# A change to a kernel

A Trainium2 kernel in Tile. Each change is traced through the code before it is run; then its result is given, and at the end why.

## The inputs

From the reference program:

~~~python
D_MODEL = 1024
BATCH = 1
SEQ = 512
DEPTH = 1
HEAD_DIM = 64
D_MIX = D_MODEL
GDN_HEADS = (D_MIX // 2) // HEAD_DIM
GDN_WIDTH = GDN_HEADS * HEAD_DIM
SWA_Q_HEADS = (D_MIX - GDN_WIDTH) // HEAD_DIM
SWA_KV_HEADS = 2
SWA_GROUP = SWA_Q_HEADS // SWA_KV_HEADS
SWA_WIDTH = SWA_Q_HEADS * HEAD_DIM
SWA_KV_WIDTH = SWA_KV_HEADS * HEAD_DIM
WINDOW = 128
CONV_WIDTH = 4
CHUNK = 64
D_FF = ((8 * D_MODEL // 3 + 255) // 256) * 256
PROJ_WIDTH = 4 * GDN_WIDTH + 2 * GDN_HEADS + SWA_WIDTH + 2 * SWA_KV_WIDTH
EPS = 1e-6
N_META = 16
N_BRANCH = 4
POOL_WINDOWS = (2, 4, 8, 16)
POOL_GROUP = 64
POOL_W = POOL_GROUP * 4
MLA_HEADS = 8
QK_NOPE = 64
QK_ROPE = 32
V_DIM = 64
Q_RANK = 256
KV_RANK = 128
ROPE_THETA = 10000.0
MLA_W = MLA_HEADS * V_DIM
Q_BLOCK = 128
CONF_W = 256
CONF_K = 31
SC_W = 256
SC_K = 3
IN_W = sum(IN_SPLITS)
_drawn_inputs = setup_inputs
def setup_inputs(seed=0):
    out = dict(first_inputs(seed))
    for name, value in second_inputs(seed + 1).items():
        if name != "x":
            out[name + "_2"] = value
    return out
def setup_inputs(seed=0):
    import zlib
    import numpy as np
    out = dict(_drawn_inputs(seed))
    spreads = {}
    factors = {'q_norm_w': 3.929,
     'k_norm_w': 4.373,
     'gate_bias_2': 8.0,
     'pool_scale_2': 19.297,
     'q_norm_g_2': 8.0,
     'kv_norm_g_2': 8.0,
     'conf_dw_b_2': 6.435,
     'conf_ln_g_2': 23.499,
     'conf_ln_b_2': 50.204,
     'sinks': 4.001}
    for name, (base, spread) in spreads.items():
        noise = np.random.default_rng([zlib.crc32(name.encode()), seed]).standard_normal(out[name].shape)
        drawn = base * np.exp(spread * noise) if base else spread * noise
        out[name] = __import__('jax').numpy.asarray(drawn.astype(out[name].dtype))
    for name, factor in factors.items():
        out[name] = (out[name] * factor).astype(out[name].dtype)
    return out
~~~

## The kernel

This version passes the check below. Parts that the changes do not touch are left out, as marked.

~~~python
from contextlib import ExitStack
import numpy as np
import concourse.bass as bass
import concourse.tile as tile
from concourse import mybir
F32 = mybir.dt.float32
F32R = mybir.dt.float32r
I32 = mybir.dt.int32
AF = mybir.ActivationFunctionType
ALU = mybir.AluOpType
AX = mybir.AxisListType
PSUM = bass.MemoryType.PSUM
P = 128
T = 512
D = 1024
KD = 8
NB = 4
NOSYNC = mybir.DependencyInfo(mybir.DependencyClass.NoSync, mybir.DependencyReason.DATA)
# ... lines 19 to 26 stand in the diff
OUT_AT = ("qkT", "Kt", "Z", "kT", "Vt", "Z")
FFN_W_AT = (0, 1, 5, 7)
STAT_AT = (2, 4)
HEADS_AT = (1, 2, 3, 5, 8, 11, 13, 15)
# ... lines 31 to 34 left out
Z2 = ("ckv", "cq", "ga", "a", "pv", "sc", "sx", "bg", "pg", "cg", "sg", "mg", "gl")
# ... lines 36 to 47 left out
for _n, _w in (("ident", 128), ("negq", 128), ("tri", 128), ("negm", 128), ("lev", 128), ("dist", 256),
# ... lines 49 to 73 left out
def _rope():
    inv = (1.0 / (10000.0 ** (np.arange(0, 32, 2, dtype=np.float32) / np.float32(32)))).astype(np.float32)
# ... lines 76 to 86 left out
def _pack(inp):
    f = {k: np.asarray(v) for k, v in inp.items()}
    def tiles(w, cols=None):
# ... lines 90 to 104 left out
    order = []
# ... lines 106 to 122 left out
    cs = lambda o, n: [r(o + P * i, o + P * i + P) for i in range(n)]
# ... lines 124 to 151 left out
    def put(n, m):
        v[:, VEC[n]:VEC[n] + m.shape[1]] = m
    put("c", cols(f["c"][0]))
    put("b_ada", cols(f["b_ada"][0]))
    put("norm1", cols(f["norm1_w"][0]))
    put("norm2", cols(f["norm2_w"][0]))
    put("pre", cols(f["pre_norm_g_2"][0]))
    cw = f["conv_w"][0][:, 0, :].reshape(4, 12, P)
    put("conv", cw.transpose(2, 1, 0).reshape(P, 48))
    two = lambda u: np.concatenate([u, u])[:, None]
    put("gdnw", two(f["gdn_norm_w"][0]))
    put("qw", two(f["q_norm_w"][0]))
    put("kw", two(f["k_norm_w"][0]))
    put("gbias", cols(f["gate_bias_2"][0]))
    put("pscale", cols(f["pool_scale_2"][0]))
    put("qg", cols(f["q_norm_g_2"][0]))
    put("kvg", cols(f["kv_norm_g_2"][0]))
    put("cdw", f["conf_dw_w_2"][0].reshape(31, 2, P).transpose(2, 1, 0).reshape(P, 62))
    put("cdb", cols(f["conf_dw_b_2"][0]))
    put("lng", cols(f["conf_ln_g_2"][0]))
    put("lnb", cols(f["conf_ln_b_2"][0]))
    put("scw", f["sc_dw_w_2"][0].reshape(3, 2, P).transpose(2, 1, 0).reshape(P, 6))
# ... lines 174 to 177 left out
class Halves:
    def __init__(self, a, b):
        self.t = (a, b)
    def __getitem__(self, idx):
        k = idx[1]
# ... lines 183 to 189 stand in the diff
    const = pool("const")
    res = pool("res")
    wp = pool("wp")
    hm = pool("hm")
    st = pool("st")
    ps = pool("ps", space=PSUM)
    banks = {"mm": (0, 1, 2, 3), "g": (4, 5), "sm": (6, 7), "inv": (0, 1, 2), "rec": (4,), "so": (5,),
             "swa": (3, 7), "po": (6,), "out": (0, 1, 2)}
    turns = {}
    def psum(stream="mm"):
        i = turns[stream] = turns.get(stream, -1) + 1
        t = banks[stream][i % len(banks[stream])]
        return ps.tile([P, 512], F32, tag=f"b{t}", name=f"ps_{stream}")
# ... lines 203 to 205 left out
    def xtile(k):
        return res.tile([P, T], F32, name=f"x{k}", tag=f"x{k}")
    xT = [xtile(k) for k in range(KD)]
    S.dma_start(out=vec, in_=A["vec"])
    for k in range(KD):
        nc.sync.dma_start(out=xT[k], in_=A["xT"][k])
# ... lines 212 to 216 left out
    G.memset(ones, 1.0)
    def vc(name, i=0):
        return vec[:, VEC[name] + i:VEC[name] + i + 1]
    def cc(name, w, o=0):
        if CST[name] < NCB:
            return cst[:, CST[name] + o:CST[name] + o + w]
        return csta[:, CST[name] - NCB + o:CST[name] - NCB + o + w]
    ident = cc("ident", P)
    def load_w(ap, split=True, n=8, eng=V, into=None):
        raw = wp.tile([P, 8, P], F32, tag="raw", name="raw", bufs=3)
# ... lines 227 to 230 left out
        S.activation(out=hi[:, 0:n, :], in_=raw[:, 0:n, :], func=AF.Copy)
        eng.tensor_tensor(out=lo[:, 0:n, :], in0=raw[:, 0:n, :], in1=hi[:, 0:n, :].bitcast(F32), op=ALU.subtract)
        return hi, lo
    def split(src, hi, lo, scale=None, eng=V):
        S.activation(out=hi, in_=src, func=AF.Copy, scale=1.0 if scale is None else scale)
# ... lines 236 to 240 left out
        S.activation(out=t, in_=t, func=AF.Copy, scale=s)
    def mm3(dst, w, wk, x, first=True, last=True):
# ... lines 243 to 249 left out
    S.activation(out=ct, in_=c0, func=AF.Tanh, scale=0.5)
    V.scalar_tensor_tensor(out=cact, in0=ct, scalar=1.0, in1=c0, op0=ALU.add, op1=ALU.mult)
    V.tensor_scalar(out=cact, in0=cact, scalar1=0.5, scalar2=None, op0=ALU.mult)
    mod = const.tile([P, 48], F32, name="mod")
    def gemv(how, acc, views, after=None):
        n = acc.shape[1]
        for k, src in enumerate(views):
            c = cact[:, k:k + 1]
            if how == "V":
                if k == 0:
                    ins = V.tensor_scalar(out=acc, in0=src, scalar1=c, scalar2=None, op0=ALU.mult)
                    if after is not None:
                        tc.add_manual_dep(ins.ins, after.ins.name, NOSYNC, reason="order")
# ... lines 263 to 266 left out
            else:
                S.activation(out=src, in_=src, func=AF.Copy, scale=c)
                G.tensor_tensor(out=acc, in0=acc, in1=src, op=ALU.add)
    early = []
    def early_slots():
        for tag, n in (("qkT", 8), ("Z", 8), ("Kt", 1), ("Vt", 1), ("kT", 4), ("qT", 4)):
            if n == 1:
                t = gp.tile([P, 4, T], F32, tag=tag, name="ada")
                early.extend(t[:, i, :] for i in range(4))
            else:
                early.extend(gp.tile([P, T], F32, tag=tag, name="ada", bufs=n) for _ in range(n))
    def ada1_load(k):
        raws = []
        for i in range(4):
            t = early.pop(0)
            nc.sync.dma_start(out=t, in_=A["ada1"][k, i])
            raws.append(t)
        return raws
    def adaln1(k, how, raws, after=None):
        views = [raws[kk // 2][:, kk % 2 * 2 * P:kk % 2 * 2 * P + 2 * P] for kk in range(KD)]
        pt = psum("sm")
        if how == "E":
# ... lines 289 to 292 left out
        else:
            acc = accp.tile([P, T], F32, tag="acc", name="acc", bufs=2)[:, 0:2 * P]
            gemv(how, acc, views, after)
# ... lines 296 to 302 stand in the diff
            raws = ring()
            w = 2 * T // len(raws)
            for n, raw in enumerate(raws):
                nc.sync.dma_start(out=raw, in_=src[:, n * w:(n + 1) * w])
# ... lines 307 to 312 stand in the diff
        c = 16 + 4 * g
        for j in range(4):
# ... lines 315 to 320 stand in the diff
        p_ = t.shape[0]
        yt = st.tile([P, 32], F32, tag="rsy" + sfx, name="rsy", bufs=2)
        zt = st.tile([P, 32], F32, tag="rsz" + sfx, name="rsz", bufs=2)
        y, z = yt[0:p_, 0:w], zt[0:p_, 0:w]
        V.tensor_scalar(out=y.bitcast(I32), in0=t.bitcast(I32), scalar1=1, scalar2=None, op0=ALU.logical_shift_right)
        V.tensor_scalar(out=y.bitcast(I32), in0=y.bitcast(I32), scalar1=-1.0, scalar2=float(0x5F3759DF),
                        op0=ALU.mult, op1=ALU.add)
# ... lines 328 to 331 left out
    def work(w=T):
        return st.tile([P, TM], F32, tag="work", name="work", bufs=4)[:, 0:w]
    def rms_stat(tiles, n, width=T, scratch=work):
        acc = st.tile([P, T], F32, tag="sqacc", name="sqacc")
        S.activation(out=acc[:, 0:width], in_=tiles[0], func=AF.Square)
# ... lines 337 to 341 left out
        pt = psum("sm")
        for b in range(nb):
            w = min(P, width - b * P)
            ins = E.matmul(pt[0:w, b:b + 1], acc[:, b * P:b * P + w], ones[:, 0:1], start=True, stop=True)
        w = min(P, width)
        rs = st.tile([P, NB], F32, tag="rs", name="rs", bufs=2)
        V.tensor_scalar(out=rs[0:w, 0:nb], in0=pt[0:w, 0:nb], scalar1=1.0 / n, scalar2=EPS, op0=ALU.mult, op1=ALU.add)
        rsqrt(rs[0:w, 0:nb], nb)
        return rs, ins
    def rms_spread(rs, width=T):
        bc = psum("g")
        for b in range(-(-width // P)):
            w = min(P, width - b * P)
            ins = E.matmul(bc[:, b * P:b * P + w], rs[0:w, b:b + 1].to_broadcast([w, P]), ident[0:w, 0:w],
                           start=True, stop=True)
        return bc, ins
    def rms_bc(tiles, n, width=T):
# ... lines 359 to 361 left out
        V.scalar_tensor_tensor(out=a, in0=mod[:, sc:sc + 1], scalar=1.0, in1=w, op0=ALU.add, op1=ALU.mult)
        t1 = work()
        V.tensor_tensor(out=t1, in0=xt, in1=bc, op=ALU.mult)
        S.activation(out=t1, in_=t1, func=AF.Identity, scale=a, bias=mod[:, sh:sh + 1])
        split(t1, hh, hl)
    gp = pool("gp")
    gs = pool("gs")
    sw = pool("sw")
    early_slots()
    raws, fw = [], []
    def first_w(i):
        if i == 0:
            raw = wp.tile([P, 8, P], F32, tag="raw", name="raw", bufs=3)[:, :, 0:64]
            nc.sync.dma_start(out=raw, in_=A["gab"])
            w = sw.tile([P, 8, 64], F32R, tag="sc", name="wgab", bufs=2)
# ... lines 377 to 381 left out
        raw = load_w(A["win"][FIRST[i] - 1], split=False)
# ... lines 383 to 413 left out
        for w, pt in zip(fw[1:], fp[1:]):
            mm3(pt, w, [k], [h[k]], first=k == 0, last=k == KD - 1)
    started = dict(zip(FIRST, fp))
    def spare_w(i):
        raw = load_w(A["win"][i - 1], split=False)
        parts = []
        for n in range(2):
            a_, b_ = [gp.tile([P, T], F32R, tag="qkT", name="wfirst", bufs=8) for _ in range(2)]
# ... lines 422 to 429 left out
        pt = psum()
        mm3(pt, w, range(KD), h)
        return pt
    def g2k(tag, bufs=1, dt=F32):
        return gp.tile([P, T], dt, tag=tag, name=tag, bufs=bufs)
# ... lines 435 to 437 left out
    pt = proj(0)
    gab = xtile(0)
    S.activation(out=gab[0:64, :], in_=pt[0:64, :], func=AF.Copy)
    pt = psum("sm")
# ... lines 442 to 446 left out
    S.activation(out=gsum, in_=ptv[:, :, 0:16], func=AF.Copy)
    V.tensor_tensor(out=gsum, in0=ptv[:, :, 32:48], in1=gsum, op=ALU.add)
    b8 = lambda ap: ap.rearrange("p (b h) -> p b h", b=NB)
    r8 = lambda ap: ap.rearrange("p (o h) -> p o h", o=1).to_broadcast([P, NB, 8])
    xa, mn, ea, z, z2, po, ga, beta = [sp[:, i, :] for i in range(8)]
    V.tensor_tensor(out=b8(xa), in0=gsum[:, :, 0:8], in1=r8(rows[:, 0:8]), op=ALU.add)
    S.activation(out=b8(beta), in_=gsum[:, :, 8:16], func=AF.Tanh, scale=0.5)
    V.tensor_scalar(out=beta, in0=beta, scalar1=0.5, scalar2=0.5, op0=ALU.mult, op1=ALU.add)
    V.tensor_scalar(out=mn, in0=xa, scalar1=-1.0, scalar2=None, op0=ALU.mult)
    V.tensor_tensor(out=mn, in0=mn, in1=xa, op=ALU.min)
    S.activation(out=ea, in_=mn, func=AF.Exp)
    V.tensor_scalar(out=z, in0=ea, scalar1=2.0, scalar2=None, op0=ALU.add)
    V.reciprocal(out=z, in_=z)
    V.tensor_tensor(out=z, in0=z, in1=ea, op=ALU.mult)
    V.tensor_tensor(out=z2, in0=z, in1=z, op=ALU.mult)
    V.tensor_scalar(out=po, in0=z2, scalar1=1.0 / 17, scalar2=None, op0=ALU.mult)
    for d in (15, 13, 11, 9, 7, 5, 3):
        V.scalar_tensor_tensor(out=po, in0=po, scalar=1.0 / d, in1=z2, op0=ALU.add, op1=ALU.mult)
    V.scalar_tensor_tensor(out=po, in0=po, scalar=1.0, in1=z, op0=ALU.add, op1=ALU.mult)
    V.tensor_scalar(out=xa, in0=xa, scalar1=0.0, scalar2=None, op0=ALU.max)
    V.scalar_tensor_tensor(out=po, in0=po, scalar=2.0, in1=xa, op0=ALU.mult, op1=ALU.add)
    al = gs.tile([P, 8], F32, name="al")
    S.activation(out=al, in_=rows[:, 8:16], func=AF.Exp)
    V.scalar_tensor_tensor(out=b8(ga), in0=b8(po), scalar=-1.0, in1=r8(al), op0=ALU.mult, op1=ALU.mult)
    pt = psum("sm")
    E.matmul(pt[:, 0:32], cc("tri", P), ga, start=True, stop=True)
    gcol = gs.tile([P, 32], F32, name="gcol")
    V.tensor_copy(out=gcol, in_=pt[:, 0:32])
    egc = gs.tile([P, 32], F32, name="egc")
    S.activation(out=egc, in_=gcol, func=AF.Exp)
    pt = psum("sm")
    E.matmul(pt[:, 0:32], ones, ga, start=True, stop=True)
    kdx = gs.tile([P, 32], F32, name="kdx")
    V.tensor_tensor(out=kdx, in0=pt[:, 0:32], in1=gcol, op=ALU.subtract)
    S.activation(out=kdx, in_=kdx, func=AF.Exp)
    dec = gs.tile([P, 4, 4], F32, name="dec")
    for e in range(2):
        S.activation(out=dec[64 * e:64 * e + 64, :, :].rearrange("p q b -> p b q"),
                     in_=pt[64 * e:64 * e + 64, 0:32].rearrange("p (b q e) -> p b q e", b=NB, e=2)[:, :, :, e], func=AF.Exp)
    pt = psum("sm")
    E.transpose(pt[0:32, 0:P], gcol, ident)
    grow = gs.tile([32, P], F32, name="grow")
    S.activation(out=grow, in_=pt[0:32, 0:P], func=AF.Copy)
    gdram = tc.dram_tile([32, P], F32, name="gdram")
    S.dma_start(out=gdram, in_=grow)
    Zf, Zi, qkT = {}, {}, {}
    for b in range(NB):
        for e in range(2):
            Zf[b, e] = gp.tile([P, T], F32, tag="Z", name="Z", bufs=8)
            nc.sync.dma_start(out=Zf[b, e].rearrange("p (q t) -> p q t", q=4),
                              in_=gdram.rearrange("(o b q e) t -> o b q e t", o=1, b=NB, e=2)[:, b, :, e, :].to_broadcast([P, 4, P]))
    hconv = const.tile([P, 48], F32, name="hconv")
    V.tensor_scalar(out=hconv, in0=vec[:, VEC["conv"]:VEC["conv"] + 48], scalar1=0.5, scalar2=None, op0=ALU.mult)
    turn = [0]
# ... lines 501 to 513 stand in the diff
        S.activation(out=th, in_=y, func=AF.Tanh)
        ins = V.scalar_tensor_tensor(out=dst, in0=th, scalar=1.0, in1=y, op0=ALU.add, op1=ALU.mult)
        for f in fill[0:FILL]:
            with tc.issue_after(ins.ins):
                f()
        del fill[0:FILL]
    def kstat(pt, dst, scale):
        sq = work()
        S.activation(out=sq, in_=pt, func=AF.Square)
        V.tensor_reduce(out=dst, in_=sq.rearrange("p (g d) -> p g d", d=64), axis=AX.X, op=ALU.add)
        V.tensor_scalar(out=dst, in0=dst, scalar1=scale, scalar2=EPS, op0=ALU.mult, op1=ALU.add)
        rsqrt(dst, 8)
    qT, kT = {}, {}
    rk = gs.tile([P, 3, NB * 8], F32, name="rk")
    Kt = gp.tile([P, 4, T], F32, tag="Kt", name="Kt")
    Vt = gp.tile([P, 4, T], F32, tag="Vt", name="Vt")
    gz = gp.tile([P, 4, T], F32, tag="gz", name="gz")
    rq = gs.tile([P, 3, NB * 8], F32, name="rq")
    x16 = gs.tile([P, T], F32, name="x16")
    tile_of = lambda kind, p: 1 + 6 * (p // 2) + 2 * kind + p % 2
    def head_sums(src, dst, p):
        pt = psum("g")
        tr4(src, pt)
        sq = work()
        S.activation(out=sq, in_=pt, func=AF.Square)
        V.tensor_reduce(out=dst.rearrange("p (b q e) -> p b q e", b=NB, e=2)[:, :, p, :],
# ... lines 540 to 542 left out
        kT[p] = g2k("kT", 4)
# ... lines 544 to 546 left out
        V.tensor_scalar(out=rk[:, 0, :], in0=rk[:, 0, :], scalar1=EPS, scalar2=None, op0=ALU.add)
        V.reciprocal(out=rk[:, 1, :], in_=rk[:, 0, :])
        V.tensor_tensor(out=rk[:, 1, :], in0=rk[:, 1, :], in1=beta, op=ALU.mult)
        V.tensor_copy(out=rk[:, 2, :], in_=rk[:, 0, :])
        rsqrt(rk[:, 2, :], 32)
        V.tensor_tensor(out=rk[:, 2, :], in0=rk[:, 2, :], in1=rk[:, 0, :], op=ALU.mult)
    def key_rows(p):
        pt = psum("g")
        for b in range(NB - 1):
            E.transpose(pt[:, b * P:(b + 1) * P], kT[p][:, b * P:(b + 1) * P], ident)
        w = (NB - 1) * P
        V.tensor_tensor(out=Kt[:, p, 0:w].rearrange("p (b e d) -> p b e d", e=2, d=64),
                        in0=pt[:, 0:w].rearrange("p (b e d) -> p b e d", e=2, d=64),
                        in1=kdx.rearrange("p (b q e o) -> p b q e o", b=NB, e=2, o=1)[:, 0:NB - 1, p, :, :]
                        .to_broadcast([P, NB - 1, 2, 64]), op=ALU.mult)
    def queries(p):
        qT[p] = g2k("qT", 4)
        conv_silu(tile_of(1, p), p, qT[p])
        head_sums(qT[p], rq[:, 0, :], p)
    def values(p):
        vT = xtile(6 + p % 2)
        conv_silu(tile_of(2, p), 8 + p, vT)
        pt = psum("g")
        tr4(vT, pt)
        V.tensor_tensor(out=Vt[:, p, :].rearrange("p (b e d) -> p b e d", e=2, d=64),
                        in0=pt.rearrange("p (b e d) -> p b e d", e=2, d=64),
                        in1=rk[:, 2, :].rearrange("p (b q e o) -> p b q e o", b=NB, e=2, o=1)[:, :, p, :, :]
                        .to_broadcast([P, NB, 2, 64]), op=ALU.mult)
    def a3(t):
        return t.rearrange("p (b t) -> p b t", b=NB)
    def bcm(ap):
# ... lines 578 to 589 stand in the diff
        def part(q):
            hd = b * 8 + 2 * q + e
            V.scalar_tensor_tensor(out=dt[:, q * P:(q + 1) * P], in0=gr[:, q * P:(q + 1) * P],
                                   scalar=gcol[:, hd:hd + 1], in1=cc("negm", P), op0=ALU.subtract, op1=ALU.add)
# ... lines 594 to 597 left out
    per_head = lambda t, n=16: t.rearrange("p (h o) -> p h o", o=1).to_broadcast([P, t.shape[1], n])
    per_row = lambda t, n=32: t.rearrange("p (o r) -> p o r", o=1).to_broadcast([P, n, t.shape[1]])
    def key_products(b, e):
        at = Zf[b, e]
        o, sl_ = 64 * e, slice(b * P, (b + 1) * P)
        kk = []
        def part(q):
            if q == 0:
                kk.append(psum("blk"))
                for i in range(4):
                    E.matmul(kk[0][:, i * P:(i + 1) * P], kT[i][o:o + 64, sl_], kT[i][o:o + 64, sl_], start=True, stop=True)
            c, hd = slice(q * P, (q + 1) * P), b * 8 + 2 * q + e
            V.scalar_tensor_tensor(out=at[:, c], in0=kk[0][:, c], scalar=rk[:, 1, hd:hd + 1], in1=qkT[b, e][:, c],
                                   op0=ALU.mult, op1=ALU.mult)
            if q == 3:
                for g in range(4):
                    w = slice(32 * g, 32 * g + 32)
                    S.activation(out=c32[0][w, b * 8 + e:b * 8 + 8:2, :], in_=a3(at)[w, :, w], func=AF.Copy)
        fill.extend(lambda q=q: part(q) for q in range(4))
    c32 = []
    def block_inverse():
        lo = gs.tile([P, T], F32R, tag="on", name="a16l")
        hi = gs.tile([P, T], F32R, tag="tt", name="a16h")
        av = c32[0][:, :, 0:16]
        V.tensor_scalar(out=av, in0=av, scalar1=cc("m2", 1), scalar2=None, op0=ALU.mult)
        V.scalar_tensor_tensor(out=av, in0=c32[0][:, :, 16:32], scalar=cc("m2", 1, 1), in1=av, op0=ALU.mult, op1=ALU.add)
        split(av, g16(hi), g16(lo))
        sel = [sw.tile([P, T], F32R, tag=t, name="sel", bufs=2 if t == "pT" else 1) for t in ("ksT", "Vs", "pT", "pT")]
        for j in range(4):
            G.tensor_tensor(out=a3(sel[j]), in0=bcm(cc("blk", P)),
                            in1=cc("m16", 16)[:, j:16:4].rearrange("p (j o) -> p j o", o=1).to_broadcast([P, 4, P]), op=ALU.mult)
        x = g16(x16)
        V.tensor_copy(out=x, in_=per_row(cc("m16", 16)))
        for j in range(15):
            n = 15 - j
            ne = n + n % 2
            pt = psum("blk")[:, 0:32 * ne]
            for i, w in enumerate((lo, hi)):
                E.matmul(pt, sel[j % 4][:, j // 4 * P:j // 4 * P + P], g16(w)[:, :, 16 - ne:16], start=i == 0, stop=i == 1)
            tmp = gs.tile([P, T], F32, tag="vn", name="tmp", bufs=2)[:, 0:32 * n].rearrange("p (h r) -> p h r", r=n)
# ... lines 638 to 702 stand in the diff
    h3 = lambda t: t.rearrange("p (h d) -> p h d", h=8)
    blk = lambda t, b, hd: t[b, hd % 2][:, hd // 2 * P:hd // 2 * P + P]
    def recur(b):
        s = slice(b * P, (b + 1) * P)
        St = states[-1]
        tt = gs.tile([P, 4, P], F32, tag="tt", name="tt")
        if b:
# ... lines 710 to 715 stand in the diff
        lo, hi = slice(0, 64), slice(64, P)
        half = lambda t, hd, r, c: t[b, hd % 2][r, hd // 2 * P + c.start:hd // 2 * P + c.stop]
        hs = lambda hd: slice(hd * 64, hd * 64 + 64)
        for hd in range(8):
# ... lines 720 to 733 stand in the diff
                o = 64 * (hd % 2)
                q = hd // 2
                E.matmul(pS[o:o + 64, q * 64:(q + 1) * 64], Kt[:, q, b * P + o:b * P + o + 64], vn[:, hd * 64:(hd + 1) * 64],
                         start=True, stop=True)
            Sn = gs.tile([P, 4, 64], F32, tag="St", name="St", bufs=3)
            psv = pS[:, 0:256].rearrange("p (q d) -> p q d", q=4)
            if b:
                V.tensor_tensor(out=Sn, in0=St, in1=dec[:, :, b:b + 1].to_broadcast([P, 4, 64]), op=ALU.mult)
                V.tensor_tensor(out=Sn, in0=Sn, in1=psv, op=ALU.add)
# ... lines 743 to 748 stand in the diff
        on = gs.tile([P, T], F32, tag="on", name="on")
        if b:
            state_product(on, qT, St, b, "so")
        po_ = psum("so")
        for hd in range(8):
            E.matmul(po_[:, hd * 64:(hd + 1) * 64], blk(qkT, b, hd), vn[:, hd * 64:(hd + 1) * 64], start=True, stop=True)
        if b:
            V.tensor_tensor(out=on, in0=on, in1=po_, op=ALU.add)
        else:
            S.activation(out=on, in_=po_, func=AF.Copy)
        sq = work()
        S.activation(out=sq, in_=on, func=AF.Square)
        f0 = gs.tile([P, 8], F32, tag="fs", name="fs", bufs=2)
        V.tensor_reduce(out=f0, in_=h3(sq), axis=AX.X, op=ALU.add)
        V.tensor_tensor(out=f0, in0=f0, in1=rq[:, 1, b * 8:b * 8 + 8], op=ALU.mult)
        V.tensor_scalar(out=f0, in0=f0, scalar1=EPS, scalar2=None, op0=ALU.add)
# ... lines 765 to 774 stand in the diff
        S.activation(out=th, in_=pt, func=AF.Tanh, scale=0.5)
        V.scalar_tensor_tensor(out=gz[:, p, :], in0=th, scalar=1.0, in1=pt, op0=ALU.add, op1=ALU.mult)
        G.tensor_scalar(out=gz[:, p, :], in0=gz[:, p, :], scalar1=hgw, scalar2=None, op0=ALU.mult)
    hgw = const.tile([P, 1], F32, name="hgw")
    V.tensor_scalar(out=hgw, in0=vc("gdnw"), scalar1=0.5, scalar2=None, op0=ALU.mult)
    qkw = const.tile([P, 1], F32, name="qkw")
    V.tensor_tensor(out=qkw, in0=vc("qw"), in1=vc("kw"), op=ALU.mult)
    ring2 = lambda: [sw.tile([P, 4, 256], F32, tag="sc", name="ada", bufs=2).rearrange("p a b -> p (a b)")]
    banks.update({"mm": (0, 1, 2), "blk": (3, 7), "sm": (6,)})
    keys(0)
    queries(0)
    adaln2(0, "A", ring2)
    for p in range(1, 4):
# ... lines 788 to 792 left out
        if p == ADA_AT[0]:
            adaln2(1, "A", ring2)
    key_scales()
    c32.append(sw.tile([P, 32, 32], F32, tag="sc", name="c32", bufs=2))
# ... lines 797 to 800 left out
    for n, f in enumerate(rest):
# ... lines 802 to 807 left out
        if n in ADA_AT[1]:
            adaln2(2 + ADA_AT[1].index(n), "A", ring2)
    for p in range(4):
        key_rows(p)
    V.tensor_scalar(out=rq[:, 0, :], in0=rq[:, 0, :], scalar1=EPS, scalar2=None, op0=ALU.add)
    rsqrt(rq[:, 0, :], 32)
    V.scalar_tensor_tensor(out=rq[:, 1, :], in0=rq[:, 0, :], scalar=1.0 / 4096, in1=rq[:, 0, :], op0=ALU.mult, op1=ALU.mult)
    V.tensor_scalar(out=rq[:, 2, :], in0=rq[:, 0, :], scalar1=0.125, scalar2=None, op0=ALU.mult)
    pt = proj(17)
    kraw = xtile(6)
    S.activation(out=kraw, in_=pt, func=AF.Copy)
    pt = psum("g")
    tr4(kraw, pt)
    rks = gs.tile([P, 8], F32, name="rks")
    kstat(pt, rks, 1.0 / 64)
    V.tensor_tensor(out=kraw.rearrange("p (g d) -> p g d", d=64), in0=pt.rearrange("p (g d) -> p g d", d=64),
                    in1=rks.rearrange("p (g o) -> p g o", o=1).to_broadcast([P, 8, 64]), op=ALU.mult)
    pt = psum("g")
    tr4(kraw, pt)
    ksT = sw.tile([P, T], F32, name="ksT")
    V.tensor_scalar(out=ksT, in0=pt, scalar1=qkw, scalar2=None, op0=ALU.mult)
    pt = proj(18)
    vraw = xtile(7)
    S.activation(out=vraw, in_=pt, func=AF.Copy)
    pt = psum("g")
    tr4(vraw, pt)
    Vs = sw.tile([P, T], F32, name="Vs")
# ... lines 835 to 841 stand in the diff
        qsT.append(t)
        pt = psum("g")
        tr4(t, pt)
# ... lines 845 to 852 stand in the diff
        sc = sw.tile([P, 4, 256], F32, tag="sc", name="sc", bufs=2)
        for jj in range(2):
            pp = psum("swa")
            for j in (2 * jj, 2 * jj + 1):
                f = (j % 2) * 256
                k0 = (b - 1) * P if b else 0
                E.matmul(pp[:, f + c0_:f + 256], qsT[j][o:o + 64, b * P:(b + 1) * P], ksT[o:o + 64, k0:(b + 1) * P],
                         start=True, stop=True)
            for j in (2 * jj, 2 * jj + 1):
                f = (j % 2) * 256
                V.scalar_tensor_tensor(out=sc[:, j, c0_:256], in0=pp[:, f + c0_:f + 256],
                                       scalar=rqs[:, j, b, kv:kv + 1], in1=cc("dist", 256 - c0_, c0_),
                                       op0=ALU.mult, op1=ALU.add)
        sm = gs.tile([P, 4, 4], F32, tag="smx", name="smx", bufs=2)
        mx, es, dn, nm = [sm[:, i, :] for i in range(4)]
        V.tensor_reduce(out=mx, in_=sc[:, :, c0_:256], axis=AX.X, op=ALU.max)
        V.tensor_tensor(out=mx, in0=mx, in1=cc("slope", 4, 4 * kv), op=ALU.mult)
        V.tensor_tensor(out=mx, in0=mx, in1=rows[:, 16 + 4 * kv:20 + 4 * kv], op=ALU.max)
        V.tensor_scalar(out=nm, in0=mx, scalar1=-1.0, scalar2=None, op0=ALU.mult)
        V.tensor_tensor(out=es, in0=rows[:, 16 + 4 * kv:20 + 4 * kv], in1=mx, op=ALU.subtract)
        S.activation(out=es, in_=es, func=AF.Exp)
        for j in range(4):
            S.activation(out=sc[:, j, c0_:256], in_=sc[:, j, c0_:256], func=AF.Exp, scale=2.0 ** -(4 * kv + j + 1),
                         bias=nm[:, j:j + 1], accum_out=dn[:, j:j + 1])
        V.tensor_tensor(out=dn, in0=dn, in1=es, op=ALU.add)
        V.reciprocal(out=dn, in_=dn)
        for j in range(4):
# ... lines 880 to 925 stand in the diff
    def mixed_split(c):
        for k in (4, 5, 6, 7, 0, 1, 2, 3):
            split((qsT[k - 4] if k >= 4 else gz[:, k, :])[:, c], mixed[k][0][:, c], mixed[k][1][:, c])
    def old_slots(tag):
        if tag in ("Kt", "Vt", "gz"):
            t = gp.tile([P, 4, T], F32R, tag=tag, name="kept")
            return [t[:, i, :] for i in range(4)]
        if tag == "sc":
            ts = [sw.tile([P, 4, 256], F32R, tag=tag, name="kept", bufs=2).rearrange("p a b -> p (a b)") for _ in range(2)]
            return [t[:, i * T:(i + 1) * T] for t in ts for i in range(2)]
        return [gp.tile([P, T], F32R, tag=tag, name="kept", bufs=4 if tag in ("kT", "qT") else 8) for _ in range(4)]
    def kept_w(ap, tag):
        raw = load_w(ap, split=False)
        t = old_slots(tag)
        for n in range(2):
            split(raw[:, 4 * n:4 * n + 4, :].rearrange("p a b -> p (a b)"), t[2 * n], t[2 * n + 1])
        return Halves(t[0], t[2]), Halves(t[1], t[3])
    wout = {}
    def out_proj(c, also=()):
        for n, m in enumerate((4, 5, 6, 7, 0, 1, 2, 3)):
            if m not in wout:
                wout[m] = load_w(A["wout"][m]) if n < 2 else kept_w(A["wout"][m], OUT_AT[n - 2])
# ... lines 948 to 961 left out
    V.scalar_tensor_tensor(out=a2, in0=mod[:, 32:40], scalar=1.0, in1=vec[:, VEC["norm2"]:VEC["norm2"] + KD],
                           op0=ALU.add, op1=ALU.mult)
# ... lines 964 to 972 left out
        return rms_stat([x[:, c] for x in xT], D, 256, lambda: sw.tile([P, T], F32, tag="pT", name="sq", bufs=2))
# ... lines 974 to 988 left out
    rs, ins = half_stat(HALF[1])
    with tc.issue_after(ins.ins):
        first_half(2, HALF[0])
    bc, ins = rms_spread(rs, 256)
# ... lines 993 to 1002 left out
    for j in range(NF):
# ... lines 1004 to 1013 left out
        S.activation(out=th, in_=pg, func=AF.Tanh, scale=0.5)
        fa = ff.tile([P, T], F32, tag="fa", name="fa", bufs=2)
        V.scalar_tensor_tensor(out=fa, in0=th, scalar=1.0, in1=pg, op0=ALU.add, op1=ALU.mult)
        V.tensor_tensor(out=fa, in0=fa, in1=pu, op=ALU.mult)
        ah = ff.tile([P, T], F32R, tag=f"ah{j}", name=f"ah{j}")
        al_ = ff.tile([P, T], F32R, tag=f"al{j}", name=f"al{j}")
        split(fa, ah, al_, scale=0.5)
# ... lines 1021 to 1024 left out
        if j in (8, 12):
            adaln2(6 + (j == 12), "V", lambda: [ff.tile([P, T], F32, tag=late.pop(), name="ada") for _ in range(2)])
    for m in range(KD):
        pt = psum()
# ... lines 1029 to 1032 left out
        V.scalar_tensor_tensor(out=xT[m], in0=pt, scalar=mod[:, 40 + m:41 + m], in1=xT[m], op0=ALU.mult, op1=ALU.add)
# ... lines 1034 to 1084 left out
    def znorm(name, i, dst, full=False):
        for pt, c in zproj(name, i, full):
            d = dst[:, c] if full else dst
            ins = V.tensor_tensor(out=d, in0=pt, in1=rstd[:, c], op=ALU.mult)
# ... lines 1089 to 1092 left out
    def zsilu(name, i, dst=None):
# ... lines 1094 to 1097 left out
        dst = z if dst is None else dst
# ... lines 1099 to 1133 left out
    raw = load_w(A["win2"][0], split=False)
# ... lines 1135 to 1146 left out
    NK = 2
# ... lines 1148 to 1154 left out
    raw = load_w(A["wukv"], split=False).rearrange("p a b -> p (a b)")
# ... lines 1156 to 1243 left out
    def short_conv(i):
# ... lines 1245 to 1250 left out
        wj = lambda j: vc("scw", 3 * i + j)
# ... lines 1252 to 1293 left out
    def mla_head(hd):
        if hd % 4 == 0:
            raw = load_w(A["wuq"][hd // 4], split=False)
# ... lines 1297 to 1308 left out
        kb = hd % NK
# ... lines 1310 to 1344 left out
        po_ = psum("o")
        for b in range(NB + 1):
            nk = NM if b == 0 else P
            i0 = max(b - 1, 0)
# ... lines 1349 to 1432 left out
    for k in range(KD):
        raw = wp.tile([P, 8, P], F32, tag="raw", name="raw", bufs=3)
# ... lines 1435 to 1443 left out
    for b in range(NB):
# ... lines 1445 to 1447 left out
        for n in range(2):
# ... lines 1449 to 1454 left out
            pp = sa.tile([P, T], F32, tag=("ph", "pl")[n], name="pp", bufs=2)
            pts.append(pp)
            for c in (slice(0, T),) if n == 0 or b < NB - 1 else (slice(0, 256), slice(256, T)):
                po_ = psum()[:, 0:c.stop - c.start]
# ... lines 1459 to 1496 left out
~~~

## The check

Each version is built for the chip and then run in the instruction-level simulator with its race detector on. The run must end, and the outputs must be finite and agree with the reference within bounds. A version can fail by a data race, a semaphore race, a deadlock, NaN or inf, wrong values, a read of memory that it has not written, or a refusal by the build. The simulator fills memory that was never written with NaN and refuses most reads of bytes that still belong to an earlier tile. Tile gives a tile its slot at its first write; tiles of one tag take their slots in the order in which the code first writes them, while other ready work may be reordered; a deadlock over slots is found when the kernel is built.

## Change 1, to the kernel above

~~~diff
--- before.py
+++ after.py
@@ -19,8 +19,12 @@
 FIRST = (0, 1, 2, 7)
 SPARE = (3, 8)
 ADA_ON = "VAEVAVEV"
-ADA_AT = (2, (3, 4), (3, 6))
-TURNS = (0, 0, 1, 1, 0, 2, 1, 2, 3, 2, 3, 3)
+ADA_AT = (2, (3, 4))
+DENSE = ("Q0", "i0", "Q1", "i0", "Q2", "i0", "Q3", "i0", "z0", "i0", "z1", "d0", "z2", "z3")
+CHAIN = ("r0", "i1", "s", "a4", "r0", "i1", "s", "r0", "i1", "s", "r0", "i1", "s", "s",
+         "r1", "i1", "s", "r1", "d1", "s", "s", "r1", "o0", "i2", "s", "r1", "i2", "s", "a4", "s", "a5", "r1", "i2", "s",
+         "r2", "i2", "s", "i2", "s", "o0", "r2", "d2", "s", "r2", "o1", "s", "i3", "r2", "i3", "s", "r2", "i3", "s",
+         "r3", "i3", "s", "i3", "s", "o1", "r3", "d3", "s", "r3", "o2", "s", "a5", "r3", "s", "o2", "s", "o3", "o3")
 FILL = 8
 TAPS = 2
 INV_AT = 3
@@ -183,7 +187,19 @@
         return self.t[k // 4][:, k % 4 * P:k % 4 * P + P]
 def build(ctx, tc, A, out):
     nc = tc.nc
-    V, S, G, E = nc.vector, nc.scalar, nc.gpsimd, nc.tensor
+    V, S, G = nc.vector, nc.scalar, nc.gpsimd
+    class Ordered:
+        strict, last = False, None
+        def put(self, ins):
+            if self.strict and self.last is not None:
+                tc.add_manual_dep(ins.ins, self.last.ins.name, NOSYNC, reason="order")
+            self.last = ins
+            return ins
+        def matmul(self, *a, **k):
+            return self.put(nc.tensor.matmul(*a, **k))
+        def transpose(self, *a, **k):
+            return self.put(nc.tensor.transpose(*a, **k))
+    E = Ordered()
     scope = [ctx]
     def pool(name, bufs=1, **kw):
         return scope[0].enter_context(tc.tile_pool(name=name, bufs=bufs, **kw))
@@ -296,7 +312,7 @@
             for j in range(2):
                 E.matmul(pt[:, j:j + 1], acc[:, j * P:(j + 1) * P], ones[:, 0:1], start=True, stop=True)
         V.tensor_tensor(out=mod[:, k:k + 9:8], in0=pt[:, 0:2], in1=vec[:, VEC["b_ada"] + k:VEC["b_ada"] + k + 9:8], op=ALU.add)
-    def adaln2(g, how, ring):
+    def adaln2_steps(g, how, ring):
         views = []
         for i in range(4):
             src = A["ada2"][g, i].rearrange("p a b -> p (a b)")
@@ -307,6 +323,7 @@
                 views += [raw[:, j:j + T] for j in range(0, w, T)]
         acc = accp.tile([P, T], F32, tag="acc", name="acc", bufs=2)
         gemv(how, acc, views)
+        yield
         pt = psum("sm")
         for j in range(4):
             E.transpose(pt[:, j * P:(j + 1) * P], acc[:, j * P:(j + 1) * P], ident)
@@ -315,6 +332,10 @@
             S.activation(out=acc[:, j * P:(j + 1) * P], in_=pt[:, j * P:(j + 1) * P], func=AF.Copy,
                          accum_out=mod[:, c + j:c + j + 1])
         V.tensor_tensor(out=mod[:, c:c + 4], in0=mod[:, c:c + 4], in1=vec[:, VEC["b_ada"] + c:VEC["b_ada"] + c + 4], op=ALU.add)
+        yield
+    def adaln2(g, how, ring):
+        for _ in adaln2_steps(g, how, ring):
+            pass
     accp = pool("accp", 2)
     last_rs = [None]
     def rsqrt(t, w, sfx=""):
@@ -501,13 +522,11 @@
     fill = []
     def conv_silu(i, ct_, dst):
         pt = proj(i)
-        raw = xtile(turn[0] % 2)
-        S.activation(out=raw, in_=pt, func=AF.Copy)
         y = xtile(2 + turn[0] % 2)
         wj = lambda j: hconv[:, ct_ * 4 + j:ct_ * 4 + j + 1]
         S.activation(out=y, in_=pt, func=AF.Copy, scale=wj(3))
         for j in (1, 2, 3):
-            V.scalar_tensor_tensor(out=y[:, j:T], in0=raw[:, 0:T - j], scalar=wj(3 - j), in1=y[:, j:T],
+            V.scalar_tensor_tensor(out=y[:, j:T], in0=pt[:, 0:T - j], scalar=wj(3 - j), in1=y[:, j:T],
                                    op0=ALU.mult, op1=ALU.add)
         th = xtile(4 + turn[0] % 2)
         turn[0] += 1
@@ -578,12 +597,6 @@
         return ap.rearrange("p (o t) -> p o t", o=1).to_broadcast([P, NB, P])
     def htile(tag):
         return hm.tile([P, TM], F32, tag=tag, name=tag)[:, 0:T]
-    rot = {"n": 0}
-    def tmp_tile(b):
-        if b == 0:
-            return work()
-        rot["n"] += 1
-        return htile(f"l{4 + rot['n'] % 4}")
     def decay(b, e):
         dt = qkT[b, e] = g2k("qkT", 8)
         gr = Zf[b, e]
@@ -638,65 +651,74 @@
             V.tensor_tensor(out=tmp, in0=pt.rearrange("p (h r) -> p h r", r=ne)[:, :, ne - n:ne],
                             in1=x[:, :, j:j + 1].to_broadcast([P, 32, n]), op=ALU.mult)
             V.tensor_tensor(out=x[:, :, j + 1:16], in0=x[:, :, j + 1:16], in1=tmp, op=ALU.subtract)
+    stream_of = lambda b: "sm" if b == 0 else "inv"
+    def decayed(b):
+        s = slice(b * P, (b + 1) * P)
+        qk = [psum(stream_of(b)) for _ in range(2)]
+        for q in range(4):
+            for e in range(2):
+                o = 64 * e
+                E.matmul(qk[e][:, q * P:(q + 1) * P], kT[q][o:o + 64, s], qT[q][o:o + 64, s], start=True, stop=True)
+        for e in range(2):
+            V.tensor_tensor(out=qkT[b, e], in0=qk[e], in1=qkT[b, e], op=ALU.mult)
     def inverse(b):
-        at, x = {}, {}
-        s = slice(b * P, (b + 1) * P)
-        cs = [slice(q * P, (q + 1) * P) for q in range(4)]
+        at = {}
+        stream = stream_of(b)
+        ends = (slice(0, 64), slice(64, P))
+        def products(dst, left, right):
+            for q in range(4):
+                for r in ends:
+                    c = slice(q * P + r.start, q * P + r.stop)
+                    E.matmul(dst[r, c], left[r, c], right[r, c], start=True, stop=True)
+        zs = ([xtile(6 + e) for e in range(2)] if b == 0 else [htile(f"h{2 + e}") for e in range(2)] if b == 1 else
+              [htile(f"h{e}") for e in range(2)] if b == 2 else [gp.tile([P, T], F32, tag="Z", name="Z", bufs=8) for _ in range(2)])
+        x = ([gs.tile([P, T], F32, tag="vn", name="x", bufs=2) for _ in range(2)] if b == 0 else
+             [htile(("h6", "h7", "l0", "l1", "l2", "l3")[2 * b - 2 + e]) for e in range(2)])
         for e in range(2):
-            i = 2 * (b % 2) + e
-            o = 64 * e
-            dt = qkT[b, e]
             at[e] = Zf[b, e]
-            z = Zi[b, e] = (xtile(6 + e) if b == 0 else htile(f"h{i}") if b == 1 else
-                            htile(f"h{e}") if b == 2 else gp.tile([P, T], F32, tag="Z", name="Z", bufs=8))
+            z = Zi[b, e] = zs[e]
             xb = x16.rearrange("p (b q e o r) -> p b q e o r", b=NB, e=2, o=1, r=16)[:, b, :, e, :, :].to_broadcast([P, 4, 8, 16])
             G.tensor_tensor(out=z.rearrange("p (q k r) -> p q k r", q=4, r=16), in0=xb,
                             in1=cc("blk", P).rearrange("p (a k r) -> p a k r", a=1, r=16).to_broadcast([P, 4, 8, 16]), op=ALU.mult)
-            x[e] = (gs.tile([P, T], F32, tag="vn", name="x", bufs=2) if b == 0 else
-                    htile(f"h{4 + i}" if b < 2 else f"l{i}"))
             V.transpose(out=x[e], in_=z)
-            qk = psum("g" if b == 0 else "inv")
-            for q in range(4):
-                E.matmul(qk[:, cs[q]], kT[q][o:o + 64, s], qT[q][o:o + 64, s], start=True, stop=True)
-            V.tensor_tensor(out=dt, in0=qk, in1=dt, op=ALU.mult)
         yield
+        pp, pj = [psum(stream) for _ in range(2)], []
+        for e in range(2):
+            products(pp[e], at[e], x[e])
+            pj.append(work())
+            for r in ends:
+                V.tensor_tensor(out=a3(pj[e])[r, :, r], in0=a3(pp[e])[r, :, r],
+                                in1=bcm(cc("lev", P))[r, :, r], op=ALU.mult)
+        yield
+        pz = [psum(stream) for _ in range(2)]
         for e in range(2):
             z = Zi[b, e]
-            pp = psum("g" if b == 0 else "inv")
-            for c in cs:
-                E.matmul(pp[:, c], at[e][:, c], x[e][:, c], start=True, stop=True)
-            pj = tmp_tile(b)
-            V.tensor_tensor(out=a3(pj), in0=a3(pp), in1=bcm(cc("lev", P)), op=ALU.mult)
-            pz = psum("g" if b == 0 else "inv")
-            for c in cs:
-                E.matmul(pz[:, c], pj[:, c], z[:, c], start=True, stop=True)
-            V.tensor_tensor(out=z, in0=z, in1=pz, op=ALU.subtract)
+            products(pz[e], pj[e], z)
+            for r in ends:
+                V.tensor_tensor(out=a3(z)[r, :, r], in0=a3(z)[r, :, r], in1=a3(pz[e])[r, :, r], op=ALU.subtract)
             V.transpose(out=x[e], in_=z)
         yield
+        pp = [psum(stream) for _ in range(2)]
+        for e in range(2):
+            products(pp[e], at[e], x[e])
+            for o in (0, 64):
+                S.activation(out=a3(blank[e])[o + 32:o + 64, :, o:o + 32], in_=a3(pp[e])[o + 32:o + 64, :, o:o + 32], func=AF.Copy)
+        yield
+        pz = [psum(stream) for _ in range(2)]
         for e in range(2):
             z = a3(Zi[b, e])
-            pp = psum("g" if b == 0 else "inv")
-            for c in cs:
-                E.matmul(pp[:, c], at[e][:, c], x[e][:, c], start=True, stop=True)
-            pj = blank[e]
+            products(pz[e], blank[e], Zi[b, e])
             for o in (0, 64):
-                S.activation(out=a3(pj)[o + 32:o + 64, :, o:o + 32], in_=a3(pp)[o + 32:o + 64, :, o:o + 32], func=AF.Copy)
-            pz = psum("g" if b == 0 else "inv")
-            for c in cs:
-                E.matmul(pz[:, c], pj[:, c], Zi[b, e][:, c], start=True, stop=True)
-            for o in (0, 64):
-                S.activation(out=z[o:o + 32, :, o + 32:o + 64], in_=a3(pz)[o:o + 32, :, o + 32:o + 64], func=AF.Copy, scale=-1.0)
+                S.activation(out=z[o:o + 32, :, o + 32:o + 64], in_=a3(pz[e])[o:o + 32, :, o + 32:o + 64], func=AF.Copy, scale=-1.0)
+        yield
     def state_product(dst, xT_, St, b, stream):
-        d4 = dst.rearrange("p (q e d) -> p q e d", q=4, e=2)
-        g4 = egc[:, b * 8:b * 8 + 8].rearrange("p (q e) -> p q e", q=4)
+        pk = psum(stream).rearrange("p (e q d) -> p q e d", e=2, q=4)
+        g4 = egc[:, b * 8:b * 8 + 8].rearrange("p (q e o) -> p q e o", q=4, o=1)
         for e in range(2):
             o = 64 * e
-            pk = psum(stream)
             for q in range(4):
-                E.matmul(pk[:, q * 64:(q + 1) * 64], xT_[q][o:o + 64, b * P:(b + 1) * P], St[o:o + 64, q, :],
-                         start=True, stop=True)
-            V.tensor_tensor(out=d4[:, :, e, :], in0=pk[:, 0:256].rearrange("p (q d) -> p q d", q=4),
-                            in1=g4[:, :, e:e + 1].to_broadcast([P, 4, 64]), op=ALU.mult)
+                E.matmul(pk[:, q, e, :], xT_[q][o:o + 64, b * P:(b + 1) * P], St[o:o + 64, q, :], start=True, stop=True)
+        V.tensor_tensor(out=dst.rearrange("p (q e d) -> p q e d", q=4, e=2), in0=pk, in1=g4.to_broadcast([P, 4, 2, 64]), op=ALU.mult)
     states = [None]
     vns = [None] * NB
     hcol = lambda t: t.rearrange("p (h o) -> p h o", o=1).to_broadcast([P, 8, 64])
@@ -710,6 +732,7 @@
             state_product(tt.rearrange("p q w -> p (q w)"), kT, St, b, "rec")
             V.tensor_tensor(out=tt, in0=Vt[:, :, s], in1=tt, op=ALU.subtract)
             src = tt
+            yield
         else:
             src = Vt[:, :, s]
         px = psum("rec")
@@ -720,14 +743,17 @@
             E.matmul(px[lo, hs(hd)], half(Zi, hd, lo, lo), src[lo, hd // 2, hs(hd % 2)], start=True, stop=True)
         x1 = work()[lo, :]
         S.activation(out=x1, in_=px[lo, :], func=AF.Copy)
-        pa = psum("inv")
+        yield
+        pa = psum("rec")
         for hd in range(8):
             E.matmul(pa[hi, hs(hd)], half(Zf, hd, lo, hi), x1[:, hs(hd)], start=True, stop=True)
         V.tensor_tensor(out=tt[hi], in0=src[hi], in1=pa[hi, :].rearrange("p (q w) -> p q w", q=4), op=ALU.subtract)
+        yield
         for hd in range(8):
             E.matmul(px[hi, hs(hd)], half(Zi, hd, hi, hi), tt[hi, hd // 2, hs(hd % 2)], start=True, stop=True)
         vn = vns[b] = gs.tile([P, T], F32, tag="vn", name="vn", bufs=2)
         V.tensor_tensor(out=h3(vn), in0=h3(px), in1=hcol(rk[:, 1, b * 8:b * 8 + 8]), op=ALU.mult)
+        yield
         if b < NB - 1:
             pS = psum("rec")
             for hd in range(8):
@@ -743,6 +769,7 @@
             else:
                 V.tensor_copy(out=Sn, in_=psv)
             states.append(Sn)
+            yield
     def outputs(b):
         s = slice(b * P, (b + 1) * P)
         St, vn = states[b], vns[b]
@@ -765,10 +792,12 @@
         rsqrt(f0, 8, "s")
         V.tensor_tensor(out=f0, in0=f0, in1=rq[:, 2, b * 8:b * 8 + 8], op=ALU.mult)
         V.tensor_tensor(out=h3(on), in0=h3(on), in1=hcol(f0), op=ALU.mult)
+        yield
         pt = psum("so")
         for q in range(4):
             E.transpose(pt[:, q * P:(q + 1) * P], on[:, q * P:(q + 1) * P], ident)
         V.tensor_tensor(out=gz[:, :, s], in0=pt.rearrange("p (q t) -> p q t", q=4), in1=gz[:, :, s], op=ALU.mult)
+        yield
     def gate_z(p):
         pt = proj(13 + p)
         th = xtile(4 + p % 2)
@@ -835,7 +864,7 @@
     S.activation(out=Vs, in_=pt, func=AF.Copy)
     qsT = []
     rqs = sw.tile([P, 4, NB, 2], F32, name="rqs")
-    for j in range(4):
+    def swa_query(j):
         pt = proj(19 + j)
         t = xtile(j)
         S.activation(out=t, in_=pt, func=AF.Copy)
@@ -845,8 +874,6 @@
         kstat(pt, rqs[:, j, :, :].rearrange("p b e -> p (b e)"), 1.0 / 64)
         isl = cc("islope", 5, j)[:, 0:5:4].rearrange("p (o e) -> p o e", o=1).to_broadcast([P, NB, 2])
         V.tensor_tensor(out=rqs[:, j, :, :], in0=rqs[:, j, :, :], in1=isl, op=ALU.mult)
-    for p in range(4):
-        gate_z(p)
     def swa_scores(b, kv):
         o = 64 * kv
         c0_ = 0 if b else P
@@ -880,46 +907,63 @@
             scale_by(sc[:, j, c0_:256], dn[:, j:j + 1])
         return sc
     swa_po = [None]
-    def swa_values(b, kv, sc):
-        o = 64 * kv
-        if kv == 0:
-            swa_po[0] = psum("po")
-        po_ = swa_po[0]
-        kbs = (0, 1) if b else (1,)
-        for kb in kbs:
-            pp = psum("swa")
-            for j in range(4):
-                E.transpose(pp[:, j * P:(j + 1) * P], sc[:, j, kb * P:(kb + 1) * P], ident)
-            pT = sw.tile([P, T], F32, tag="pT", name="pT", bufs=2)
-            S.activation(out=pT, in_=pp, func=AF.Copy)
-            kblk = b - 1 + kb
-            E.matmul(po_[o:o + 64, :], Vs[:, kblk * P + o:kblk * P + o + 64], pT, start=kb == kbs[0], stop=kb == 1)
-        if kv == 1:
-            for j in range(4):
-                S.activation(out=qsT[j][:, b * P:(b + 1) * P], in_=po_[:, j * P:(j + 1) * P], func=AF.Copy)
-    swa_units = [(b, kv) for b in range(NB) for kv in range(2)]
-    swa_sc = []
-    def swa_step(n):
-        if n < len(swa_units):
-            swa_sc.append(swa_scores(*swa_units[n]))
-        if n:
-            swa_values(*swa_units[n - 1], swa_sc[n - 1])
+    def swa_steps():
+        units = [(b, kv) for b in range(NB) for kv in range(2)]
+        ready = [swa_scores(*units[0])]
+        yield
+        for n, (b, kv) in enumerate(units):
+            if n + 1 < len(units):
+                ready.append(swa_scores(*units[n + 1]))
+                yield
+            o, sc, pT = 64 * kv, ready[n], []
+            kbs = (0, 1) if b else (1,)
+            for kb in kbs:
+                pp = psum("swa")
+                for j in range(4):
+                    E.transpose(pp[:, j * P:(j + 1) * P], sc[:, j, kb * P:(kb + 1) * P], ident)
+                pT.append(sw.tile([P, T], F32, tag="pT", name="pT", bufs=2))
+                S.activation(out=pT[-1], in_=pp, func=AF.Copy)
+            yield
+            if kv == 0:
+                swa_po[0] = psum("po")
+            po_ = swa_po[0]
+            for kb, t in zip(kbs, pT):
+                kblk = b - 1 + kb
+                E.matmul(po_[o:o + 64, :], Vs[:, kblk * P + o:kblk * P + o + 64], t, start=kb == kbs[0], stop=kb == 1)
+            if kv == 1:
+                for j in range(4):
+                    S.activation(out=qsT[j][:, b * P:(b + 1) * P], in_=po_[:, j * P:(j + 1) * P], func=AF.Copy)
+            yield
     blank = [accp.tile([P, T], F32, tag="acct", name="blank", bufs=2) for _ in range(2)]
     for t in blank:
         G.memset(t, 0.0)
     steps = [inverse(b) for b in range(NB)]
     ring_x = lambda: [xtile(4), xtile(5)]
-    for n, b in enumerate(TURNS):
-        if n <= len(swa_units):
-            swa_step(n)
-        if n in ADA_AT[2]:
-            adaln2(2 + len(ADA_AT[1]) + ADA_AT[2].index(n), "A", ring_x)
-        with tc.high_priority(offset=1000):
-            done = next(steps[b], "done") == "done"
-        if done:
-            for f in (recur, outputs):
-                with tc.high_priority(offset=1000):
-                    f(b)
+    running = {("s", 0): swa_steps()}
+    for g in (4, 5):
+        running["a", g] = adaln2_steps(g, "A", ring_x)
+    for b in range(NB):
+        running["i", b], running["r", b], running["o", b] = steps[b], recur(b), outputs(b)
+    def step(name):
+        kind, i = name[0], int(name[1:] or 0)
+        if kind == "Q":
+            swa_query(i)
+        elif kind == "z":
+            gate_z(i)
+        else:
+            with tc.high_priority(offset={"r": 2000, "s": 0, "a": 0}.get(kind, 1000)):
+                if kind == "d":
+                    decayed(i)
+                else:
+                    next(running[kind, i], None)
+    banks["sm"] = (6, 7)
+    for name in DENSE:
+        step(name)
+    banks.update({"inv": (0, 1), "rec": (4, 5), "so": (2,), "sm": (6,)})
+    E.strict, E.last = True, None
+    for name in CHAIN:
+        step(name)
+    E.strict = False
     mixed = [(hm.tile([P, TM], F32R, tag=f"h{p}", name="mh")[:, 0:T], hm.tile([P, TM], F32R, tag=f"l{p}", name="ml")[:, 0:T])
              for p in range(8)]
     HALF = (slice(0, 256), slice(256, T))
~~~

### Trace

**Step 1. Inventory, in diff order.**
- `ADA_AT` loses its third entry. `TURNS` gives way to the lists `DENSE` and `CHAIN`.
- `E` becomes `Ordered`. While `strict` is set, each matmul or transpose gets a NoSync edge to the previous one.
- `adaln2` becomes the generator `adaln2_steps`: gemv, then yield, then `psum("sm")` with four transposes, then yield.
- `conv_silu` drops `raw` and reads `pt` (PSUM) in its three taps.
- `tmp_tile` is removed. `decayed` is split out of `inverse`, which now has five yields, streams "sm" or "inv", and 64-row blocks.
- `state_product` uses one bank instead of two.
- `recur` and `outputs` become generators, and `pa` moves to "rec".
- `swa_query` becomes a function and the `gate_z` loop is removed. `swa_steps` is a generator using "swa" and "po".
- The driver sets "sm" to (6, 7) for `DENSE`. For `CHAIN` it sets inv=(0,1), rec=(4,5), so=(2,), sm=(6,), with `E.strict` on.

**Step 2. conv_silu.** `V.scalar_tensor_tensor(out=y[:, j:T], in0=pt[:, 0:T - j], ...)` has one tensor from PSUM and one from SBUF. The PSUM page of the Trainium skill allows VectorE at most one PSUM tensor input, so this is legal. `y` is fully written by the preceding activation with `wj(3)`. The tile `pt` merely lives through three more reads. Closed.

**Step 3. Does DENSE finish inverse(0)?** `inverse` yields after the setup, level product, level subtract, second product and last copies: five. `DENSE` holds "i0" after Q0, Q1, Q2, Q3 and z0: five. "d0" follows z1. Each i0 step takes two "sm" tiles, on banks 6 and 7. `products` fills only the diagonal 64x64 blocks, and the readers restrict themselves to `[r, :, r]` or to blocks inside those. In the last steps `[o + 32:o + 64, :, o:o + 32]` and `[o:o + 32, :, o + 32:o + 64]` lie inside the diagonal blocks. `blank` is zeroed by the memset, and `pj` is written on the same blocks that `products(pz[e], pj[e], z)` reads. No unwritten bytes are read. The queries and gates finish before the chain, so `qsT`, `rqs` and `gz` exist.

**Step 4. Does "rec" rotate safely with px held?** The turns run from 0.
- b=0: `px` on bank 4, `pa` on 5, `pS` on 4. `px` is drained by `vn` before `pS`.
- b=1: `state_product` on 5, `px` on 4, `pa` on 5, `pS` on 4.
- b=2 repeats b=1, and b=3 ends at `pa` on 5.

`px` stays on 4 while 5 turns over, and no chain step uses "g". No cycle arises here.

**Step 5. "inv", "so", "swa" and the SBUF slots.** Every "inv" step takes banks 0 and 1, and its readers sit in the same step. `outputs` takes bank 2 up to three times, each tile read before the next one. "swa" uses 3 and 7; two tiles per step, both drained inside the step. `vn` has two slots: `vn2` needs `vn0` freed, and "o0" comes in the second row, before r2. `pT` takes two per unit, consumed by that unit's value step before the next unit's transposes. These hold in strict order.

**Step 6. Bank 6 in the chain: can "sm" and "po" overlap?** Both lists read (6,), and the pool `ps` has the default `bufs=1`, so tag `b6` is one slot. The step numbers of `swa_steps` decide it.
- Call 1 is scores 0.
- Call 2 is scores 1, call 3 transposes 0, call 4 values 0.
- In general, values n is call 3n+4 up to n=6. Call 23 is transposes 7 and call 24 is values 7.

Values with kv=0 run `swa_po[0] = psum("po")`. The same tile takes the kv=1 matmuls three calls later, and then the four copies into `qsT`. The tile is therefore live over calls 4 to 7, 10 to 13, 16 to 19 and 22 to 24.

**Step 7. Where do the second "a" steps fall?** Counting "s" in `CHAIN`:
- The first row has five: after i1 four times, then one more.
- The second row: `"r1", "i1", "s"` is 6; `"r1", "d1", "s", "s"` is 7 and 8; `"r1", "o0", "i2", "s"` is 9; `"r1", "i2", "s"` is 10; then `"a4"`; then `"s"` is 11.

The first "a4", in the first row, only did the loads and the gemv, up to the new `yield`. So the second "a4" executes `pt = psum("sm")` and the four `E.transpose(pt[...], acc[...], ident)`, directly after call 10.

Call 10 is values 2, unit (1, 0), with kv=0. It wrote a fresh "po" tile on b6. That tile's remaining accessors are the kv=1 matmuls and the copies of call 13, in the third row (`"r2", "i2", "s"`).

**Step 8. Does anything break the wait?** The a4 transposes are the first writers of the next `b6` tile, so they need the "po" tile released. Its release needs call 13's matmuls `E.matmul(po_[o:o + 64, :], ...)` and the reads after them.

Under `E.strict` each PE instruction carries a dependency on the one before it in code order. The direction matches the existing use in `gemv`, where `add_manual_dep(ins.ins, after.ins.name, ...)` puts `ins` after `after`. Call 13's matmuls therefore follow the a4 transposes through an unbroken chain.

The transposes wait for the slot, the slot waits for call 13, and call 13 waits for the transposes. That is a cycle. `tc.high_priority` only changes priority and cannot remove an edge. The removed version called `adaln2` with the same two lists but without PE edges, so the later matmuls could go ahead there.

**Step 9. Is it repeated?** Counting on: the third row holds calls 13 to 18. In the fourth row i3 gives 19 and 20, d3 gives 21, and `"r3", "o2", "s"` is 22. Then comes "a5", its second step. Call 22 is values 6, unit (3, 0), and that tile is read to the end at call 24. The same cycle occurs a second time.

**Step 10. Other places, briefly.** The single-bank `state_product` writes `pk[:, q, e, :]` at offset e*256 + q*64, disjoint columns that all start fresh and do not accumulate. Its read has one PSUM tensor. Uses of `tmp_tile` in parts left out cannot be seen; no printed line still calls it.

**Step 11. Weighing.** No illegal operand or unwritten read emerged. The bank 6 cycle is independent of timing, because slot order and the strict PE chain both follow code order. It should be found while the kernel is built and scheduled, before any value is computed. The forecast is a deadlock over the slot of `b6`, at the second "a4".

Verdict before the run: it deadlocks (chance of passing: 4 in 100).

### Result

The version deadlocked.

~~~text
DeadlockException: Deadlock detected!
Tile x0_3352 (needed by I-3364, InstDMACopy from kernel.py::1002) is waiting for a slot of tag 'x0' (without tag= or offset=, a tile's tag is its name) of pool 'res' (bufs=1); all of that tag's slots are held by x0_1705.
Tile x1_3353 (needed by I-3365, InstDMACopy from kernel.py::1002) is waiting for a slot of tag 'x1' (without tag= or offset=, a tile's tag is its name) of pool 'res' (bufs=1); all of that tag's slots are held by x1_1769.
Tile x2_3354 (needed by I-3366, InstDMACopy from kernel.py::1002) is waiting for a slot of tag 'x2' (without tag= or offset=, a tile's tag is its name) of pool 'res' (bufs=1); all of that tag's slots are held by x2_1849.
Tile x3_3355 (needed by I-3367, InstDMACopy from kernel.py::1002) is waiting for a slot of tag 'x3' (without tag= or offset=, a tile's tag is its name) of pool 'res' (bufs=1); all of that tag's slots are held by x3_1929.
Tile kept_3470 (needed by I-3471, InstActivation from kernel.py::251) is waiting for a slot of tag 'Kt' of pool 'gp' (bufs=1); all of that tag's slots are held by Kt_645.
Tile raw_3537 (needed by I-3538, InstDMACopy from kernel.py::243) is waiting for a slot of tag 'raw' (without tag= or offset=, a tile's tag is its name) of pool 'wp' (bufs=3); all of that tag's slots are held by raw_3432, raw_3468, raw_3501.
Tile kept_3436 (needed by I-3440, InstActivation from kernel.py::251) is waiting for a slot of tag 'qkT' of pool 'gp' (bufs=8); all of that tag's slots are held by kept_3434, kept_3435, qkT_749, qkT_750, qkT_751, qkT_752, qkT_753, qkT_754.
Tile kept_3505 (needed by I-3509, InstActivation from kernel.py::251) is waiting for a slot of tag 'Z' of pool 'gp' (bufs=8); all of that tag's slots are held by Z_2902, Z_2903, Z_634, Z_636, Z_638, Z_640, kept_3503, kept_3504.
Tile ps_sm_2594 (needed by I-2595, InstMatmult from kernel.py::201) is waiting for a slot of tag 'b6' of pool 'ps' (bufs=1); all of that tag's slots are held by ps_po_2591.
[cut]
~~~

## Why change 1 failed

Another version passed the same check. Against the failing version (the hunks that bear on the fault; 2 others are left out):

~~~diff
--- before.py
+++ after.py
@@ -21,10 +21,11 @@
 ADA_ON = "VAEVAVEV"
 ADA_AT = (2, (3, 4))
 DENSE = ("Q0", "i0", "Q1", "i0", "Q2", "i0", "Q3", "i0", "z0", "i0", "z1", "d0", "z2", "z3")
-CHAIN = ("r0", "i1", "s", "a4", "r0", "i1", "s", "r0", "i1", "s", "r0", "i1", "s", "s",
-         "r1", "i1", "s", "r1", "d1", "s", "s", "r1", "o0", "i2", "s", "r1", "i2", "s", "a4", "s", "a5", "r1", "i2", "s",
-         "r2", "i2", "s", "i2", "s", "o0", "r2", "d2", "s", "r2", "o1", "s", "i3", "r2", "i3", "s", "r2", "i3", "s",
-         "r3", "i3", "s", "i3", "s", "o1", "r3", "d3", "s", "r3", "o2", "s", "a5", "r3", "s", "o2", "s", "o3", "o3")
+CHAIN = ("r0", "i1", "s", "a4", "r0", "i1", "s", "r0", "i1", "s", "r0", "i1", "s", "s", "r1", "i1",
+         "s", "r1", "d1", "s", "s", "r1", "o0", "i2", "s", "r1", "i2", "s", "s", "r1", "i2", "s",
+         "r2", "i2", "s", "a4", "i2", "s", "a5", "o0", "r2", "d2", "s", "r2", "o1", "s", "i3", "r2",
+         "i3", "s", "r2", "i3", "s", "r3", "i3", "s", "a5", "i3", "s", "o1", "r3", "d3", "s", "r3",
+         "o2", "s", "r3", "s", "o2", "s", "o3", "o3")
 FILL = 8
 TAPS = 2
 INV_AT = 3
~~~

The line that shows the cause is `ps_sm_2594 ... waiting for a slot of tag 'b6' ... held by ps_po_2591`. During the chain `"sm": (6,)` and `"po": (6,)` share the single slot `b6`.

In `swa_steps`, values 2 is call 10. It opens a "po" tile that stays in use until values 3, call 13. `CHAIN` puts the second "a4" straight after call 10, and that step's `pt = psum("sm")` takes `b6` next. Its transposes wait for the "po" tile. `E.strict` puts call 13's matmuls behind those transposes, and the tile is freed only after call 13.

The ids fit: 2591 leaves room for two value matmuls before 2594. The slots `Z_2902, Z_2903`, likely those of `inverse(3)`, come later, so this is likely the second "a4" and not the second "a5". The other waiting tiles shown are likely queued behind the cycle.

The rule comes from the code (`bufs=1`, the manual edges) and the message. In the passing kernel the same banks met, but no edge kept later value matmuls behind the `adaln2` transposes.

The new `CHAIN` cures it: the second "a4" follows call 13 and the second "a5" follows call 19, both after a "po" tile closes.

On a chip. The build stops while the instructions are being ordered, so no program exists and nothing reaches a chip.

The trace in hindsight. Steps 6 to 8 decided it; their call numbers 10, 13 and 22 recount correctly.

- Step 1, "`state_product` uses one bank instead of two": the old one took two tiles, but by the printed lists `"rec": (4,)` and `"so": (5,)` both lay in one bank, one after the other.
- Step 3, "Each i0 step takes two "sm" tiles": the first takes none.
- Step 5, "Every "inv" step takes banks 0 and 1": setup steps take none. "`pT` takes two per unit": the two units of b=0 take one. "two tiles per step" for "swa": the transposes of b=0 take one, and the value steps take none.
- Step 6, "three calls later": for the last tile it is two, 22 to 24, as its own list says.

Step 9's second cycle follows from the code but was not run alone; the passing version lacks it.

Step 10 missed that `state_product` writes one bank from row tiles 0 and 64 back to back, which the PSUM page forbids at the same time. That fault was not run.

To carry over. When a change forces one engine into code order, follow each single-slot PSUM tag shared by two streams: no other stream may take the slot between a tile's first write and its last use on that engine.
